# A change to a kernel

A Trainium2 kernel in raw Bass. Each change is traced through the code before it is run; then its result is given, and at the end why.

## The inputs

From the reference program:

~~~python
D_MODEL = 4096
BATCH = 1
SEQ = 256
DEPTH = 1
MLA_HEADS = 16
Q_LORA_RANK = 1024
KV_LORA_RANK = 512
QK_NOPE_DIM = 128
QK_ROPE_DIM = 64
QK_HEAD_DIM = QK_NOPE_DIM + QK_ROPE_DIM
V_HEAD_DIM = 128
MLA_WIDTH = MLA_HEADS * V_HEAD_DIM
ROPE_THETA = 10000.0
Q_BLOCK = 128
DIL_GROUPS = ((128, 1), (512, 4), (2048, 16))
N_DIL_GROUPS = 3
DSWA_HEADS_PER_GROUP = 8
DSWA_HEADS = N_DIL_GROUPS * DSWA_HEADS_PER_GROUP
DSWA_HEAD_DIM = 128
DSWA_QKV_WIDTH = DSWA_HEADS * DSWA_HEAD_DIM
DSWA_WIDTH = DSWA_HEADS_PER_GROUP * DSWA_HEAD_DIM
REL_BUCKETS = 32
REL_MAX_DISTANCE = 1024
DEEPNORM_ALPHA = (2.0 * DEPTH) ** 0.25
DEEPNORM_BETA = (8.0 * DEPTH) ** -0.25
LN_EPS = 1e-5
RMS_EPS = 1e-6
NEG_INF = -1e30
IN_SPLITS = (
    Q_LORA_RANK,
    KV_LORA_RANK + QK_ROPE_DIM,
    DSWA_QKV_WIDTH,
    DSWA_QKV_WIDTH,
    DSWA_QKV_WIDTH,
    MLA_WIDTH,
    DSWA_WIDTH,
    D_MODEL,
    D_MODEL,
)
IN_WIDTH = sum(IN_SPLITS)
DSWA_V_START = IN_OFFSETS[3]
~~~

The reference program's inputs, by name, type and shape:

~~~text
x: float32 [1, 256, 4096]
emb_ln_g: float32 [4096]
emb_ln_b: float32 [4096]
rel_bias: float32 [32, 24]
w_in: float32 [1, 4096, 22080]
q_a_norm_g: float32 [1, 1024]
w_q_b: float32 [1, 1024, 3072]
kv_a_norm_g: float32 [1, 512]
w_kv_b: float32 [1, 512, 4096]
w_o_mla: float32 [1, 2048, 4096]
w_o_dswa: float32 [1, 1024, 4096]
w_out: float32 [1, 4096, 4096]
ln_g: float32 [1, 4096]
ln_b: float32 [1, 4096]
~~~

## The kernel

This version passes the check below. Parts that the changes do not touch are left out, as marked.

~~~python
import numpy as np
from contextlib import ExitStack, contextmanager
import concourse.bass as bass
from concourse import mybir
F32 = mybir.dt.float32
F32R = mybir.dt.float32r
ALU = mybir.AluOpType
ACT = mybir.ActivationFunctionType
AX = mybir.AxisListType
P = 128
D = 4096
SEQ = 256
TT = SEQ // P
Q_RANK, KV_RANK = 1024, 512
MLA_HEADS, NOPE, ROPE, HD = 16, 128, 64, 128
QHD = NOPE + ROPE
MLA_W = MLA_HEADS * HD
GROUPS = ((128, 1), (512, 4), (2048, 16))
NG, GH = len(GROUPS), 8
# ... lines 20 to 34 left out
RES, LEN = 4, SEQ // 4
NDR, NDL = 2 * RES - 1, 2 * LEN - 1
ROWLEN = NDR * NDL
PITCH = 896
CW = 512
RING = 4
XPARTS = 4
AHEAD = 3
KT = D // P
QUAD = CW // HD
# ... lines 45 to 71 left out
        self.slots, self.kt, self.width, self.side = slots, kt, width, side
class Section:
    def __init__(self, name, turns, chunks):
        self.name, self.turns, self.chunks = name, turns, chunks
        self.per_slot, self.per_chunk = sum(c.slots for c in chunks), len(chunks)
def sections():
    def full(col, per, side, w="in"):
# ... lines 79 to 82 left out
    half = (KV_RANK + ROPE) // 2
# ... lines 84 to 118 left out
        s.slot0, s.chunk0 = slot, chunk
# ... lines 120 to 124 left out
SECTIONS, NSLOTS, NCHUNKS = sections()
SEC = {s.name: s for s in SECTIONS}
def at(i, per, base):
    return base if i is None else i * per + base
# ... lines 129 to 141 left out
class Steps:
    def __init__(self, engine, sem):
        self.engine, self.sem, self.n, self.i, self.per = engine, sem, 0, None, 0
    def enter(self, i, per):
        self.i, self.per, self.base = i, per, self.n
    def leave(self, turns_):
        if self.i is not None:
            assert self.n - self.base == self.per, (self.sem, self.n - self.base)
            self.n = self.base + self.per * turns_
            self.i = None
    def done(self, ins):
        ins.then_inc(self.sem, 1)
        self.n += 1
    def wait(self):
        self.engine.wait_ge(self.sem, at(self.i, self.per, self.n))
# ... lines 157 to 160 left out
def bias_dmas(head):
    return 2 * TT if head < QUAD else 2
def bias_arrivals(head):
    return 16 * sum(bias_dmas(n) for n in range(head + 1) if n % 2 == head % 2)
def program(nc, x, emb_g, emb_b, rel_bias, w_in, qa_g, w_qb, kva_g, w_kvb, w_om, w_od, w_out, ln_g, ln_b, out):
    ident_c = nc.inline_tensor(np.eye(P, dtype=np.float32), name="identity_const").ap()
# ... lines 167 to 172 stand in the diff
        base = (nc.sbuf_base + 31) // 32 * 32
        OPER = base
        RINGS = OPER + 64 * K
        R_A = RINGS + 48 * K
        R_B = R_A + 32 * K
        R_C = R_B + 16 * K
        SMALL = R_C + 32 * K
        def sb(name, at_, shape, dt=F32):
            return nc.alloc_sbuf_tensor_at(name, shape, dt, offset=at_).ap()
# ... lines 182 to 186 left out
        x_sb = sb("x_sb", R_A, [P, TT, D])
        am_hi = sb("am_hi", R_A, [P, MLA_HEADS, SEQ], F32R)
        am_lo = sb("am_lo", R_A + 16 * K, [P, MLA_HEADS, SEQ], F32R)
        resid = sb("resid", R_A, [P, TT, D])
        bucket_sb = sb("bucket_sb", R_B, [BUCKETS + NG, ROWLEN])
        rowsb = sb("rowsb", R_B + 4 * K, [NG * GH, PITCH])
        relb = sb("relb", R_B + 8 * K, [BUCKETS + NG, NG * GH])
        qa_hi = sb("qa_hi", R_B, [P, Q_RANK // P, SEQ], F32R)
        qa_lo = sb("qa_lo", R_B + 8 * K, [P, Q_RANK // P, SEQ], F32R)
        b_hi = sb("b_hi", R_B, [P, GH, SEQ], F32R)
# ... lines 197 to 202 stand in the diff
        qa_sb = sb("qa_sb", R_C + 24 * K, [P, TT, Q_RANK])
        q_sb = sb("q_sb", R_C + 24 * K, [P, TT, 2, QHD])
        v_sb = sb("v_sb", R_C + 27 * K, [P, TT, 2, HD])
        qnT = sb("qnT", R_C + 29 * K, [P, 2, SEQ])
        a_sb = sb("a_sb", R_C, [P, TT, CW])
        dv_sb = sb("dv_sb", R_C + 4 * K, [P, TT, CW])
        dqT = sb("dqT", R_C + 8 * K, [P, QUAD, SEQ])
        dkT = sb("dkT", R_C + 12 * K, [P, QUAD, SEQ])
# ... lines 211 to 218 stand in the diff
        rope_sb = sb("rope_sb", o + 512, [P, 2, TT, ROPE])
        kpeT = sb("kpeT", o + 1536, [ROPE, SEQ])
        NV = 2 * KT + Q_RANK // P + KV_RANK // P
        gains = sb("gains", o + 2560, [P, NV])
        stat = sb("stat", o + 2880, [P, 16])
# ... lines 224 to 228 left out
        TAIL = o + 3296
        vecs = sb("vecs", TAIL, [NV, P])
        bn = sb("bn", TAIL + 512, [P, TT, D // CW, 6])
        kva_sb = sb("kva_sb", TAIL + 1024, [P, TT, KV_RANK + ROPE])
        ropet = sb("ropet", TAIL + 6 * K, [P, TT, ROPE])
# ... lines 234 to 240 left out
        probsT = sb("probsT", TAIL + 8 * K, [P, 2, TT, SEQ])
        qrope = sb("qrope", R_C + 31 * K, [P, TT, 2, ROPE])
        bias_sb = sb("bias_sb", TAIL, [P, 2, TT * SEQ])
        s_sb = sb("s_sb", TAIL + 4 * K, [P, TT * SEQ])
        dprobs = sb("dprobs", TAIL + 6 * K, [P, TT * SEQ])
        dprobsT = sb("dprobsT", TAIL + 8 * K, [P, TT * SEQ])
# ... lines 247 to 253 stand in the diff
        BK = [ctx.enter_context(nc.psum_tensor(f"bank{n}", [P, CW], F32)) for n in range(4)]
        bA, bB, bC, bD = BK
        def sem(name):
            return ctx.enter_context(nc.semaphore(name))
        w_loaded = [sem(f"w_loaded{n}") for n in range(RING)]
        w_hi_ready, w_lo_ready, slot_done, acc_free = (sem(n) for n in ("w_hi_ready", "w_lo_ready", "slot_done", "acc_free"))
        x_loaded = [sem(f"x_loaded{n}") for n in range(XPARTS)]
        consts_loaded, bias_in = sem("consts_loaded"), sem("bias_in")
        vector_step, pool_step, sqrt_ready, var_ready = (sem(n) for n in ("vector_step", "pool_step", "sqrt_ready", "var_ready"))
        gains_ps, gains_ready = sem("gains_ps"), sem("gains_ready")
        z_ready, hT_ps, hT_hi, hT_val, hT_lo = (sem(n) for n in ("z_ready", "hT_ps", "hT_hi", "hT_val", "hT_lo"))
        rows_ps, rows_ready, rows_ready2, rows_stored = (sem(n) for n in ("rows_ps", "rows_ready", "rows_ready2", "rows_stored"))
        sumsq_ready, normed, nT_ps, nT_hi, nT_val, nT_lo = (sem(n) for n in ("sumsq_ready", "normed", "nT_ps", "nT_hi", "nT_val", "nT_lo"))
        kpe_roped, kpe_ps, kpeT_ready = sem("kpe_roped"), sem("kpe_ps"), sem("kpeT_ready")
        gate_sig = sem("gate_sig")
        (q_evac, q_roped, qnT_ps, qpT_ps, knT_ps, qnT_ready, qpT_ready, knT_ready, scores, negmax, probs_ready,
         probsT_ps, probsT0, probsT1, o_ps, gated_ready, gT_ps, am_hi_ready, am_lo_ready) = (
            sem(n) for n in ("q_evac", "q_roped", "qnT_ps", "qpT_ps", "knT_ps", "qnT_ready", "qpT_ready", "knT_ready",
                             "scores", "negmax", "probs_ready", "probsT_ps", "probsT0", "probsT1", "o_ps",
                             "gated_ready", "gT_ps", "am_hi_ready", "am_lo_ready"))
        (dT_ps, dTA_ready, dTB_ready, dscores, dnegmax, dprobs_ready, dprobsT_ps, dprobsT_ready, do_ps, do_ready,
         mdiff_ready, mexp_ready, mix_ready, bT_ps, b_hi_ready, b_lo_ready) = (
            sem(n) for n in ("dT_ps", "dTA_ready", "dTB_ready", "dscores", "dnegmax", "dprobs_ready", "dprobsT_ps",
# ... lines 277 to 286 stand in the diff
        left = {"h": (oper_hi, oper_lo), "qa": (qa_hi, qa_lo), "kva": (kva_hi, kva_lo), "am": (am_hi, am_lo),
                "b": (b_hi, b_lo)}
        block = ctx.enter_context(nc.Block())
        def tok(t):
            return slice(t * P, (t + 1) * P)
# ... lines 292 to 295 left out
        def wait_slot_done(engine, section, i, n):
            engine.wait_ge(slot_done, at(i, section.per_slot, section.slot0 + n + 1))
        def wait_before_rewrite(engine, semaphore, section, i, n):
            if i is not None or section.slot0 + n >= RING:
                engine.wait_ge(semaphore, at(i, section.per_slot, section.slot0 + n - RING + 1))
# ... lines 301 to 310 left out
        def _(sp):
            for n in range(XPARTS):
                cols = slice(n * D // XPARTS, (n + 1) * D // XPARTS)
                sp.dma_start(x_sb[0:LEN, :, cols], x_rows[0][:, :, cols]).then_inc(x_loaded[n], 16)
            for s in SECTIONS:
                with turns(sp, s) as i:
                    first = [c.col if i is None else sp.snap(i * c.per + c.col) for c in s.chunks]
                    bare = [m for c, _, j, m in slots_of(s) if i is not None and j == 0 and c.col == 0]
                    for c, ci, j, n in slots_of(s):
# ... lines 320 to 322 left out
                        cols = rows[:, bass.ds(first[ci], c.width)]
                        ring = w_raw[:, n % RING, 0:c.kt * c.width].rearrange("p (a n) -> p a n", a=c.kt)
                        sp.dma_start(ring, cols.rearrange("(a p) n -> p a n", p=P)).then_inc(w_loaded[n % RING], 16)
            for done, count, first, last in STORES:
                sp.wait_ge(y_done_v if done == "v" else y_done_p, count)
                cols = slice(first * CW, (last + 1) * CW)
# ... lines 329 to 332 left out
        def _(pe):
            def product(s, i, c, ci, j, n):
                if j == 0 and (i is not None or s.chunk0 + ci >= 2):
                    pe.wait_ge(acc_free, at(i, s.per_chunk, s.chunk0 + ci - 1))
                pe.wait_ge(w_lo_ready, at(i, s.per_slot, s.slot0 + n + 1))
                hi, lo = left[c.left]
                result = acc[(s.chunk0 + ci) % 2]
                for a in range(c.kt):
                    k = j * c.kt + a
                    first, last = k == 0, k == c.slots * c.kt - 1
# ... lines 343 to 349 left out
                ins.then_inc(slot_done, 1)
            def hT_pair(b):
# ... lines 352 to 359 left out
                ins.then_inc(hT_ps, 1)
            def before_hT(j):
                if j == 0:
                    for b in range(3):
                        hT_pair(b)
                elif j + 2 < KT // 2:
# ... lines 366 to 372 stand in the diff
                    ins = pe.matmul(bank[0:NG * GH, 0:w], relb[:, :], bucket_sb[:, n * half:n * half + w],
                                    start=True, stop=True)
                ins.then_inc(rows_ps, 1)
            def norm_pair(src, b, event):
# ... lines 377 to 384 left out
            def mla_side(step, unit1, head1, chunks):
                if step == 1:
                    pe.wait_ge(q_roped, unit1)
                    pe.wait_ge(acc_free, chunks)
# ... lines 389 to 442 left out
            def att(g, i, j, free):
                kw = SEQ if g == 0 else P
                head = lambda h: at(i, NG * QUAD, g * QUAD + h)
                for h in range(QUAD):
                    if j == 3 * h + 1:
                        bank = BK[h % 2]
                        if h == 0:
                            pe.wait_ge(dTA_ready, at(i, 2 * NG, 2 * g + 2))
                            pe.wait_ge(dTB_ready, at(i, 2 * NG, 2 * g + 2))
# ... lines 452 to 455 left out
                    if j == 3 * h + 3:
                        pe.wait_ge(dprobs_ready, head(h) + 1)
# ... lines 458 to 462 left out
                    if j == 3 * h + 4:
                        pe.wait_ge(dprobsT_ready, head(h) + 1)
                        if h == 0:
                            pe.wait_ge(acc_free, free)
                        for t in range(TT):
                            for kt in range(kw // P):
                                v = dv_sb[:, kt if g == 0 else t, h * HD:(h + 1) * HD]
                                ins = pe.matmul(bD[:, (h % 2) * SEQ + t * P:(h % 2) * SEQ + (t + 1) * P],
                                                dprobsT[:, kt * SEQ + t * P:kt * SEQ + (t + 1) * P], v,
# ... lines 472 to 478 stand in the diff
                        pe.wait_ge(rows_ready, 1)
                        pe.wait_ge(rows_ready2, 1)
                        pe.wait_ge(normed, 1)
                    if j in (6, 7):
                        norm_pair(kva_sb, j - 6, j - 6)
                    if j == 8:
                        pe.wait_ge(kpe_roped, 1)
# ... lines 486 to 488 left out
                elif c.side == "qa1":
                    if j == 6:
                        pe.wait_ge(normed, 2)
# ... lines 492 to 499 left out
                elif c.side[:2] in ("qT", "kT"):
                    if c.side[0] == "k" and j == 1:
                        pe.wait_ge(dTA_ready, at(i, 2 * NG, 2 * int(c.side[2]) + 1))
# ... lines 503 to 505 left out
                elif c.side == "mix" and j in (8, 9):
                    if j == 8:
                        pe.wait_ge(mix_ready, at(i, 1, 1))
# ... lines 509 to 513 left out
                elif c.side in ("yd", "yd_last") and j in (2, 3):
                    if j == 2:
                        pe.wait_ge(merged, at(i, 1, 1 if i is not None else 8))
                    for hh in range(2):
                        for t in range(TT):
                            f = 2 * (j - 2) + hh
# ... lines 520 to 526 stand in the diff
                    for c, ci, j, n in slots_of(s):
                        if c.side == "hT":
                            if j == 1:
                                pe.wait_ge(gains_ready, 1)
                            before_hT(j)
                        if s.name == "unit0" and j == 0:
                            pe.wait_ge(nT_lo, (Q_RANK + KV_RANK) // P)
                        if c.left == "am" and j == 0:
                            pe.wait_ge(am_lo_ready, MLA_HEADS // 2)
                        if c.left == "b" and j == 0:
                            pe.wait_ge(b_lo_ready, GH // 2)
                        if s.name == "out0":
                            pe.wait_ge(m_lo, j + 1)
                        product(s, i, c, ci, j, n)
# ... lines 541 to 555 stand in the diff
            def split_hi(s, i, c, n):
                act.wait_ge(w_loaded[n % RING], at(i, s.per_slot // RING * 16, ((s.slot0 + n) // RING + 1) * 16))
                wait_before_rewrite(act, slot_done, s, i, n)
                w = c.kt * c.width
                act.activation(w_hi[:, n % RING, 0:w], w_raw[:, n % RING, 0:w], ACT.Copy).then_inc(w_hi_ready, 1)
            def root(event):
                act.wait_ge(var_ready, event)
                act.activation(stat[:, 2:4], stat[:, 0:2], ACT.Sqrt).then_inc(sqrt_ready, 1)
            def hT_pair(b):
                act.wait_ge(hT_ps, b + 1)
                for a in range(2):
# ... lines 567 to 569 left out
                    act.activation(h_val[:, k % 4, :], BK[b % 4][:, a * SEQ:(a + 1) * SEQ], ACT.Identity,
                                   scale=gains[:, k:k + 1], bias=gains[:, KT + k:KT + k + 1]).then_inc(hT_val, 1)
            def sums_of_squares(src, width, event):
                for t in range(TT):
                    if event or t:
                        act.wait_ge(sumsq_ready, TT * event + t)
                    act.activation(junk[:, 0:width], src[:, t, 0:width], ACT.Square,
                                   accum_out=stat[:, 4 + t:5 + t]).then_inc(sumsq_ready, 1)
# ... lines 578 to 585 left out
            def mla_side(step, u1, h1, amd):
                if step == 1:
# ... lines 588 to 590 left out
                    act.activation(qpT[:, :, :].rearrange("p a b -> p (a b)"), bC[0:ROPE, :], ACT.Copy).then_inc(qpT_ready, 1)
# ... lines 592 to 617 left out
                        act.wait_ge(dprobsT_ps, n1)
                        w = kw // P * SEQ
                        act.activation(dprobsT[:, 0:w], bC[:, 0:w], ACT.Copy).then_inc(dprobsT_ready, 1)
            def side(s, i, c, ci, j, n):
# ... lines 622 to 628 stand in the diff
                elif c.side == "kva1":
                    if j == 1:
                        act.wait_ge(acc_free, 3)
                        sums_of_squares(kva_sb, KV_RANK, 0)
                    if j == 3:
                        root(2)
                    if j in (6, 7):
                        norm_val(2 * KT + Q_RANK // P, j - 6, j - 6)
                    if j == 8:
                        act.wait_ge(kpe_ps, 1)
                        act.activation(kpeT[:, :], bC[0:ROPE, 0:SEQ], ACT.Copy).then_inc(kpeT_ready, 1)
                elif c.side == "qa1":
                    if j == 1:
                        act.wait_ge(acc_free, 4)
                        sums_of_squares(qa_sb, Q_RANK, 1)
                    if j == 3:
                        root(3)
                    if 6 <= j < 10:
                        norm_val(2 * KT, j - 6, j - 4)
# ... lines 648 to 653 stand in the diff
                    step = j + 4 if c.side == "mla_kv" else j
                    unit = i if i is not None else MLA_HEADS // 2 - (1 if c.side == "mla_last" else 2)
                    heads = bass.ds(unit * 2, 2) if i is not None else slice(2 * unit, 2 * unit + 2)
                    mla_side(step, unit + 1, unit * 2 + 1, am_hi[:, heads, :])
                elif c.side[:2] in ("qT", "kT") and j == 1:
# ... lines 659 to 661 left out
                    act.wait_ge(dT_ps, at(i, 4 * NG, 2 * e + 1))
# ... lines 663 to 665 left out
                elif c.side == "mix":
# ... lines 667 to 669 left out
                    if j == 1:
                        act.wait_ge(mdiff_ready, at(i, 1, 1))
                        act.activation(wgt[:, :, :], wgt[:, :, :], ACT.Exp).then_inc(mexp_ready, 1)
                    if j in (8, 9):
                        act.wait_ge(bT_ps, at(i, 2, j - 7))
                        act.activation(b_hi[:, bass.ds(i * QUAD + 2 * (j - 8), 2), :], BK[j - 8][:, :].rearrange("p (a b) -> p a b", a=2),
                                       ACT.Copy).then_inc(b_hi_ready, 1)
                elif c.side in ("rm", "rd", "rd_split") and j == 0:
                    wait_slot_done(act, s, i, n - 1)
                    act.activation(sig_m if c.side == "rm" else sig_d, acc[(s.chunk0 + ci - 1) % 2][:, :, :],
                                   ACT.Sigmoid).then_inc(r_sig, 1)
                elif c.side == "rd_split" and 1 <= j:
                    if j == 1:
                        act.wait_ge(slot_done, s.slot0 + KT // 2)
                        act.wait_ge(mTB_ready, 7)
                    for b in (2 * (j - 1), 2 * (j - 1) + 1):
                        act.activation(oper_hi[:, 2 * b:2 * b + 2, :], mT[:, 2 * b:2 * b + 2, :], ACT.Copy).then_inc(m_hi, 1)
                elif c.side == "yd" and j == 2:
                    act.wait_ge(mT_ps, at(i, 2, 1))
                    act.activation(mT[:, bass.ds(i * 4, 2), :], bA[:, :].rearrange("p (a b) -> p a b", a=2), ACT.Copy).then_inc(mTA_ready, 1)
                elif c.side == "yd_last":
                    if j in (2, 3):
# ... lines 692 to 699 stand in the diff
            split_hi(SECTIONS[0], None, chunk_ahead(0, 0), 0)
            root(1)
            for n in range(1, AHEAD):
                split_hi(SECTIONS[0], None, chunk_ahead(0, n), n)
            for b in range(AHEAD):
                hT_pair(b)
            for si, s in enumerate(SECTIONS):
                with turns(act, s) as i:
                    for c, ci, j, n in slots_of(s):
# ... lines 709 to 715 stand in the diff
                    y = resid[:, t, n * CW:(n + 1) * CW]
                    ins = act.activation(y, y, ACT.Identity, scale=stat[:, 6 + t:7 + t], bias=stat[:, 8 + t:9 + t])
                ins.then_inc(z_out, 1)
        @block.vector
        def _(dve):
            steps = Steps(dve, vector_step)
            def split_lo(s, i, c, n):
                dve.wait_ge(w_hi_ready, at(i, s.per_slot, s.slot0 + n + 1))
                wait_before_rewrite(dve, slot_done, s, i, n)
                w = c.kt * c.width
                dve.tensor_tensor(w_lo[:, n % RING, 0:w], w_raw[:, n % RING, 0:w], w_hi[:, n % RING, 0:w].bitcast(F32),
                                  ALU.subtract).then_inc(w_lo_ready, 1)
            def after_root(event):
                dve.wait_ge(sqrt_ready, event)
                steps.done(dve.reciprocal(stat[:, 6:8], stat[:, 2:4]))
                steps.wait()
                steps.done(dve.tensor_tensor(stat[:, 2:4], stat[:, 6:8], stat[:, 6:8], ALU.mult))
                steps.wait()
                steps.done(dve.tensor_tensor(stat[:, 2:4], stat[:, 2:4], stat[:, 0:2], ALU.mult))
                steps.wait()
                steps.done(dve.tensor_scalar(stat[:, 2:4], stat[:, 2:4], -0.5, 1.5, ALU.mult, ALU.add))
                steps.wait()
                steps.done(dve.tensor_tensor(stat[:, 6:8], stat[:, 6:8], stat[:, 2:4], ALU.mult))
                steps.wait()
            def aggregate(partials):
                for t in range(TT):
                    ins = dve.bn_aggr(pair[:, t, :], partials[:, t, :, :].rearrange("p a b -> p (a b)"))
                steps.done(ins)
                steps.wait()
                dve.tensor_copy(stat[:, 4:6], pair[:, :, 0])
                dve.tensor_scalar(stat[:, 0:2], pair[:, :, 1], 1.0, LN_EPS, ALU.mult, ALU.add).then_inc(var_ready, 1)
# ... lines 747 to 750 left out
            def evacuate(s, i, n, pieces):
                wait_slot_done(dve, s, i, n - 1)
                for dst, src in pieces:
                    ins = dve.tensor_copy(dst, src)
                ins.then_inc(acc_free, 1)
# ... lines 756 to 818 left out
            def att(g, s, i, j):
                kw = SEQ if g == 0 else P
                for h in range(QUAD):
                    head = g * QUAD + h
# ... lines 823 to 827 left out
                for h in range(QUAD):
                    head = g * QUAD + h
                    n1 = at(i, NG * QUAD, head + 1)
                    if j == 3 * h + 1:
                        dve.wait_ge(dscores, n1)
                        dve.wait_ge(bias_loaded[head % 2], at(i, bias_arrivals(NG * QUAD - 2 + head % 2), bias_arrivals(head)))
# ... lines 834 to 841 left out
                        steps.wait()
                        m = m_sb[:, g, :].rearrange("p (t h) -> p t h", t=TT)[:, :, h]
                        steps.done(dve.tensor_reduce(m, y, AX.X, ALU.max))
                        steps.wait()
                        dve.tensor_scalar(stat[:, 8:10], m, -1.0, None, ALU.mult).then_inc(dnegmax, 1)
            def side(s, i, c, ci, j, n):
                prev = acc[(s.chunk0 + ci - 1) % 2]
                free1 = chunk_index(s, i, ci)
                if c.side == "hT":
                    if j in (1, 4):
                        z_block(2 if j == 1 else 3)
                    if 0 < j and j + 2 < KT // 2:
                        hT_pair(j + 2)
                elif c.side == "kva0":
# ... lines 856 to 865 stand in the diff
                        evacuate(s, i, n, [(kva_sb[:, :, half:2 * half], prev[:, :, 0:half])])
                    if j in (3, 4, 5):
# ... lines 868 to 875 stand in the diff
                    if j in (3, 4, 5):
# ... lines 877 to 883 stand in the diff
                    silu(gm_sb[:, :, k * CW:(k + 1) * CW], prev[:, :, :], k + 1)
                elif c.side == "gm3_kv" and j == 0:
                    evacuate_q(s, i, n)
                elif c.side in ("mla", "mla_kv", "mla_last"):
# ... lines 888 to 894 left out
                    cols = lambda first, w: bass.ds(i * 2 * w + first, w) if i is not None \
# ... lines 896 to 899 left out
                elif c.side[:2] in ("qT", "kT"):
# ... lines 901 to 904 left out
                    if j == 2:
                        dst = dqT if c.side[0] == "q" else dkT
                        dve.wait_ge(dT_ps, at(i, 4 * NG, 2 * e + 2))
                        dve.tensor_copy(dst[:, 2:4, :], bB[:, :].rearrange("p (a b) -> p a b", a=2)).then_inc(dTB_ready, 1)
# ... lines 909 to 914 left out
                elif c.side in ("rm", "rd", "rd_split"):
                    if j == 0:
                        dve.wait_ge(r_sig, at(i, 2, (1 if c.side == "rm" else 2) + (0 if i is not None else 14)))
                        dve.sem_inc(acc_free, 1)
                    elif c.side == "rd_split":
                        if j == 1:
                            dve.wait_ge(slot_done, s.slot0 + KT // 2)
                        for b in (2 * (j - 1), 2 * (j - 1) + 1):
                            dve.wait_ge(m_hi, b + 1)
                            dve.tensor_tensor(oper_lo[:, 2 * b:2 * b + 2, :], mT[:, 2 * b:2 * b + 2, :],
                                              oper_hi[:, 2 * b:2 * b + 2, :].bitcast(F32), ALU.subtract).then_inc(m_lo, 1)
                elif c.side == "ym" and j == 0:
                    wait_slot_done(dve, s, i, n - 1)
                    dve.tensor_tensor(ym, prev[:, :, :], sig_m, ALU.mult).then_inc(acc_free, 1)
                elif c.side in ("yd", "yd_last"):
                    if j == 0:
                        wait_slot_done(dve, s, i, n - 1)
                        dve.tensor_tensor(sig_d, prev[:, :, :], sig_d, ALU.mult).then_inc(acc_free, 1)
                        dve.wait_ge(acc_free, free1)
                        dve.tensor_tensor(ym, ym, sig_d, ALU.add).then_inc(merged, 1)
                    if c.side == "yd" and j == 3:
                        dve.wait_ge(mT_ps, at(i, 2, 2))
                        dve.tensor_copy(mT[:, bass.ds(i * 4 + 2, 2), :], bB[:, :].rearrange("p (a b) -> p a b", a=2)).then_inc(mTB_ready, 1)
                    if c.side == "yd_last" and j in (2, 3):
                        k = 28 + 2 * (j - 2)
# ... lines 940 to 966 stand in the diff
                                         op1=ALU.add).then_inc(acc_free, 1)
                dve.wait_ge(acc_free, at(i, blocks, SEC["out0"].chunk0 + block0 + 1))
                part = bass.ds(i * blocks + block0, 1) if i is not None else slice(block0, block0 + 1)
                for t in range(TT):
                    ins = dve.bn_stats(ybn[:, t, part, :].rearrange("p a b -> p (a b)"), resid[:, t, cols])
                steps.done(ins)
            def merge_groups(s, i, j, prev):
                if j == 0:
                    silu(gate_sb[:, :, :], prev[:, :, :], at(i, 1, 5))
                    steps.done(dve.tensor_tensor(big_m, m_sb[:, 0], m_sb[:, 1], ALU.max))
                    steps.wait()
                    steps.done(dve.tensor_tensor(big_m, big_m, m_sb[:, 2], ALU.max))
                    steps.wait()
# ... lines 980 to 982 left out
                elif j == 1:
                    dve.wait_ge(mexp_ready, at(i, 1, 1))
                    steps.done(dve.tensor_tensor(den_sb, den_sb, wgt, ALU.mult))
                    steps.wait()
                    steps.done(dve.tensor_tensor(big_m, den_sb[:, 0], den_sb[:, 1], ALU.add))
                    steps.wait()
                    steps.done(dve.tensor_tensor(big_m, big_m, den_sb[:, 2], ALU.add))
                    steps.wait()
                    steps.done(dve.reciprocal(big_m, big_m))
                    steps.wait()
# ... lines 993 to 995 left out
                    steps.wait()
# ... lines 997 to 1009 left out
                elif j in (8, 9):
                    dve.wait_ge(b_hi_ready, at(i, 2, j - 7))
                    heads = bass.ds(i * QUAD + 2 * (j - 8), 2)
                    dve.tensor_tensor(b_lo[:, heads, :], BK[j - 8][:, :].rearrange("p (a b) -> p a b", a=2),
                                      b_hi[:, heads, :].bitcast(F32), ALU.subtract).then_inc(b_lo_ready, 1)
            def z_block(n):
                W = D // 4
                for t in range(TT):
                    dve.tensor_scalar(x_sb[:, t, n * W:(n + 1) * W], x_sb[:, t, n * W:(n + 1) * W], stat[:, 4 + t:5 + t],
                                      stat[:, 6 + t:7 + t], ALU.subtract, ALU.mult).then_inc(z_ready, 1)
            for n in range(D // CW):
                dve.wait_ge(x_loaded[n * XPARTS * CW // D], 32)
# ... lines 1022 to 1024 left out
            steps.wait()
# ... lines 1026 to 1039 left out
                        side(s, i, c, ci, j, n)
                        if chunk_ahead(si, n + AHEAD):
                            split_lo(s, i, chunk_ahead(si, n + AHEAD), n + AHEAD)
                    steps.leave(s.turns)
            last = D // CW - 1
# ... lines 1045 to 1056 stand in the diff
                    steps.done(dve.scalar_tensor_tensor(out=resid[:, t, cols], in0=resid[:, t, cols], scalar=stat[:, 4 + t:5 + t],
                                                        in1=ln_g_row[:, cols], op0=ALU.subtract, op1=ALU.mult))
                steps.wait()
                for t in range(TT):
                    ins = dve.scalar_tensor_tensor(out=resid[:, t, cols], in0=resid[:, t, cols], scalar=stat[:, 6 + t:7 + t],
                                                   in1=ln_b_row[:, cols], op0=ALU.mult, op1=ALU.add)
                ins.then_inc(y_done_v, 1)
        @block.gpsimd
        def _(pool):
            steps = Steps(pool, pool_step)
            def rotate(v, tmp, done, shape):
                half = ROPE // 2
                if shape is None:
                    cos, sin = rope_sb[:, 0], rope_sb[:, 1]
                    a, b = (slice(None),) * 2 + (slice(0, half),), (slice(None),) * 2 + (slice(half, ROPE),)
                else:
                    cos, sin = (rope_sb[:, n].rearrange("p t (a d) -> p t a d", a=1).broadcast_to(shape) for n in range(2))
                    a, b = (slice(None),) * 3 + (slice(0, half),), (slice(None),) * 3 + (slice(half, ROPE),)
                pool.tensor_tensor(tmp[a], v[b], sin[a], ALU.mult)
                steps.done(pool.tensor_tensor(tmp[b], v[a], sin[b], ALU.mult))
                steps.wait()
                steps.done(pool.tensor_tensor(v, v, cos, ALU.mult))
                steps.wait()
                pool.tensor_tensor(v, v, tmp, ALU.add).then_inc(done, 1)
            def load_bias(quad, head):
                g, h = head // QUAD, head % QUAD
                b = head % 2
                first = (g * GH + quad * QUAD + h) * LEN * PITCH
# ... lines 1085 to 1087 left out
                for t in range(TT if g == 0 else 1):
                    n = RES if g == 0 else 2
                    for r in range(2):
                        dst = bias_sb[r * LEN:(r + 1) * LEN, b, t * SEQ:t * SEQ + n * LEN].rearrange("p (r k) -> p r k", r=n)
                        off = (RES - 1 - r - 2 * t) * NDL + LEN - 1
                        src = bass.AP(tensor=bias_rows_d.tensor, offset=first + off, ap=[[PITCH - 1, LEN], [NDL, n], [1, LEN]])
                        pool.dma_start(dst, src).then_inc(bias_loaded[b], 16)
            for k in range(KT):
# ... lines 1096 to 1109 stand in the diff
                    pool.wait_ge(acc_free, at(i, 2, chunks0))
                    rotate(q_sb[:, :, :, NOPE:QHD], qrope, q_roped, shape)
                if turns_ is None:
                    one(None)
                else:
                    with pool.Fori(0, turns_) as i:
                        steps.enter(i, POOL_STEPS["mla"])
                        one(i)
                    steps.leave(turns_)
            pool.wait_ge(am_lo_ready, MLA_HEADS // 2)
# ... lines 1120 to 1148 stand in the diff
                for t in range(TT):
                    steps.done(pool.tensor_tensor(resid[:, t, cols], resid[:, t, cols], ln_g_row[:, cols], ALU.mult))
                steps.wait()
                for t in range(TT):
                    ins = pool.tensor_tensor(resid[:, t, cols], resid[:, t, cols], ln_b_row[:, cols], ALU.add)
                ins.then_inc(y_done_p, 1)
# ... lines 1155 to 1170 left out
~~~

## The check

Each version is built for the chip and then run in the instruction-level simulator with its race detector on. The run must end, and the outputs must be finite and agree with the reference within bounds. A version can fail by a data race, a semaphore race, a deadlock, NaN or inf, wrong values, a read of memory that it has not written, or a refusal by the build. The simulator fills memory that was never written with NaN and refuses most reads of bytes that still belong to an earlier tile.

## Change 1, to the kernel above

~~~diff
--- before.py
+++ after.py
@@ -167,6 +167,7 @@
     rope_c = nc.inline_tensor(rope_table(), name="rope_const").ap()
     bucket_c = nc.inline_tensor(bucket_table(), name="bucket_const").ap()
     group_c = nc.inline_tensor(np.repeat(np.eye(NG, dtype=np.float32), GH, axis=1), name="group_const").ap()
+    h_kept = nc.dram_tensor("h_kept", (D // CW, P, TT, CW), F32).ap()
     bias_rows_d = nc.dram_tensor("bias_rows", (NG * GH, LEN, PITCH), F32).ap()
     with ExitStack() as ctx:
         K = 1024
@@ -197,6 +198,7 @@
         b_lo = sb("b_lo", R_B + 8 * K, [P, GH, SEQ], F32R)
         ln_g_row = sb("ln_g_row", R_B, [P, D])
         h_val = sb("h_val", R_C, [P, 4, SEQ])
+        emb_rows = sb("emb_rows", R_C + 4 * K, [P, 2, 2, CW])
         gm_sb = sb("gm_sb", R_C, [P, TT, MLA_W])
         kva_hi = sb("kva_hi", R_C + 16 * K, [P, KV_RANK // P, SEQ], F32R)
         kva_lo = sb("kva_lo", R_C + 20 * K, [P, KV_RANK // P, SEQ], F32R)
@@ -211,8 +213,6 @@
         o_sb = sb("o_sb", R_C + 16 * K, [P, NG, TT, QUAD, HD])
         gate_sb = sb("gate_sb", R_C + 28 * K, [P, TT, CW])
         mT = sb("mT", R_C, [P, KT, SEQ])
-        emb_g_row = sb("emb_g_row", R_C, [P, D])
-        emb_b_row = sb("emb_b_row", R_C + 16 * K, [P, D])
         ln_b_row = sb("ln_b_row", R_C, [P, D])
         o = SMALL
         ident = sb("ident", o, [P, P])
@@ -247,7 +247,6 @@
         sig_m = sb("sig_m", TAIL, [P, TT, CW])
         sig_d = sb("sig_d", TAIL + 4 * K, [P, TT, CW])
         ym = sb("ym", TAIL + 8 * K, [P, TT, CW])
-        xbn = sb("xbn", TAIL, [P, TT, D // CW, 6])
         ybn = sb("ybn", TAIL + 512, [P, TT, D // CW, 6])
         assert TAIL + 12 * K <= nc.sbuf_usable_end, (TAIL + 12 * K, nc.sbuf_usable_end)
         acc = [ctx.enter_context(nc.psum_tensor(f"acc{n}", [P, TT, CW], F32)) for n in range(2)]
@@ -277,10 +276,11 @@
                              "dprobsT_ready", "do_ps", "do_ready", "mdiff_ready", "mexp_ready", "mix_ready", "bT_ps",
                              "b_hi_ready", "b_lo_ready"))
         bias_loaded = [sem(f"bias_loaded{n}") for n in range(2)]
-        (r_sig, merged, mT_ps, mTA_ready, mTB_ready, m_hi, m_lo, m7_hi, x_again, emb_rows, xz_ready, h_ready,
-         ln_rows, ln_rows_b, shift_ready, z_out, y_done_v, y_done_p, stored) = (
-            sem(n) for n in ("r_sig", "merged", "mT_ps", "mTA_ready", "mTB_ready", "m_hi", "m_lo", "m7_hi", "x_again",
-                             "emb_rows", "xz_ready", "h_ready", "ln_rows", "ln_rows_b", "shift_ready", "z_out", "y_done_v", "y_done_p", "stored"))
+        (r_sig, merged, mT_ps, mTA_ready, mTB_ready, m_hi, m_lo, h_done, h_stored, ln_rows, ln_rows_b, shift_ready,
+         z_out, y_done_v, y_done_p, stored) = (
+            sem(n) for n in ("r_sig", "merged", "mT_ps", "mTA_ready", "mTB_ready", "m_hi", "m_lo", "h_done", "h_stored",
+                             "ln_rows", "ln_rows_b", "shift_ready", "z_out", "y_done_v", "y_done_p", "stored"))
+        emb_loaded, h_again = ([sem(f"{name}{n}") for n in range(2)] for name in ("emb_loaded", "h_again"))
         x_rows = x[0].rearrange("(l t r) d -> r l t d", t=TT, r=2)
         out_rows = out[0].rearrange("(l t r) d -> r l t d", t=TT, r=2)
         weights = {"in": w_in[0], "qb": w_qb[0], "kvb": w_kvb[0], "om": w_om[0], "od": w_od[0], "out": w_out[0]}
@@ -366,7 +366,7 @@
                     hT_pair(j + 2)
                 pe.wait_ge(hT_lo, 2 * j + 2)
             def bias_rows():
-                pe.wait_ge(bias_in, 48)
+                pe.wait_ge(bias_in, 64)
                 half = (ROWLEN + 1) // 2
                 for n, bank in ((0, bA), (1, bB)):
                     w = min(half, ROWLEN - n * half)
@@ -472,7 +472,7 @@
                                                 start=kt == 0, stop=kt == kw // P - 1)
                         ins.then_inc(do_ps, 1)
             def side(s, i, c, ci, j):
-                if c.side == "kva0" and j == 2:
+                if c.side == "qa0" and j == 2:
                     bias_rows()
                 elif c.side == "kva1":
                     if j == 6:
@@ -520,7 +520,7 @@
                             ins = pe.transpose(BK[j - 2][:, hh * SEQ + t * P:hh * SEQ + (t + 1) * P],
                                                ym[:, t, f * P:(f + 1) * P], ident)
                     ins.then_inc(mT_ps, 1)
-            pe.wait_ge(consts_loaded, 96)
+            pe.wait_ge(consts_loaded, 80)
             pe.transpose(bD[:, 0:NV], vecs[:, :], ident[0:NV, 0:NV]).then_inc(gains_ps, 1)
             for s in SECTIONS:
                 with turns(pe, s) as i:
@@ -541,15 +541,15 @@
                         side(s, i, c, ci, j)
         @block.scalar
         def _(act):
-            for n in range(XPARTS):
-                cols = slice(n * D // XPARTS, (n + 1) * D // XPARTS)
-                act.dma_start(x_sb[LEN:P, :, cols], x_rows[1][:, :, cols]).then_inc(x_loaded[n], 16)
             act.dma_start(vecs[0:KT, :], emb_g.rearrange("(k p) -> k p", p=P)).then_inc(consts_loaded, 16)
             act.dma_start(vecs[KT:2 * KT, :], emb_b.rearrange("(k p) -> k p", p=P)).then_inc(consts_loaded, 16)
             act.dma_start(vecs[2 * KT:2 * KT + 8, :], qa_g[0].rearrange("(k p) -> k p", p=P)).then_inc(consts_loaded, 16)
             act.dma_start(vecs[2 * KT + 8:NV, :], kva_g[0].rearrange("(k p) -> k p", p=P)).then_inc(consts_loaded, 16)
             act.dma_start(ident, ident_c).then_inc(consts_loaded, 16)
-            act.dma_start(rope_sb, rope_c).then_inc(consts_loaded, 16)
+            for n in range(XPARTS):
+                cols = slice(n * D // XPARTS, (n + 1) * D // XPARTS)
+                act.dma_start(x_sb[LEN:P, :, cols], x_rows[1][:, :, cols]).then_inc(x_loaded[n], 16)
+            act.dma_start(rope_sb, rope_c).then_inc(bias_in, 16)
             act.dma_start(relb[0:BUCKETS, :], rel_bias).then_inc(bias_in, 16)
             act.dma_start(relb[BUCKETS:BUCKETS + NG, :], group_c).then_inc(bias_in, 16)
             act.dma_start(bucket_sb[:, :], bucket_c).then_inc(bias_in, 16)
@@ -622,7 +622,7 @@
                 if c.side == "hT":
                     if 0 < j and j + 2 < KT // 2:
                         hT_pair(j + 2)
-                elif c.side == "kva0" and j == 2:
+                elif c.side == "qa0" and j == 2:
                     act.wait_ge(rows_ps, 1)
                     half = (ROWLEN + 1) // 2
                     act.activation(rowsb[:, 0:half], bA[0:NG * GH, 0:half], ACT.Copy).then_inc(rows_ready, 1)
@@ -648,6 +648,8 @@
                 elif c.side[:2] == "gm" and j == 0 and c.side != "gm3_kv":
                     wait_slot_done(act, s, i, n - 1)
                     k = int(c.side[2])
+                    if k == 0:
+                        act.wait_ge(h_stored, 16 * (D // CW))
                     act.activation(gm_sb[:, :, k * CW:(k + 1) * CW], acc[(s.chunk0 + ci - 1) % 2][:, :, :],
                                    ACT.Sigmoid).then_inc(gate_sig, 1)
                 elif c.side in ("mla", "mla_kv", "mla_last"):
@@ -692,8 +694,6 @@
                         act.wait_ge(mT_ps, 14 + j - 1)
                         k = 28 + 2 * (j - 2)
                         act.activation(oper_hi[:, k:k + 2, :], BK[j - 2][:, :].rearrange("p (a b) -> p a b", a=2), ACT.Copy).then_inc(m_hi, 1)
-                    if j == 12:
-                        root(4)
             act.wait_ge(gains_ps, 1)
             act.activation(gains[:, :], bD[:, 0:NV], ACT.Copy).then_inc(gains_ready, 1)
             act.wait_ge(gains_ready, 1)
@@ -709,7 +709,7 @@
                         side(s, i, c, ci, j, n)
                         if chunk_ahead(si, n + AHEAD):
                             split_hi(s, i, chunk_ahead(si, n + AHEAD), n + AHEAD)
-            root(5)
+            root(4)
             act.wait_ge(shift_ready, 1)
             for n in END_POOL:
                 for t in range(TT):
@@ -856,10 +856,6 @@
                     half = (KV_RANK + ROPE) // 2
                     if j == 0:
                         evacuate(s, i, n, [(kva_sb[:, :, 0:half], prev[:, :, 0:half])])
-                    if j == 2:
-                        half = (ROWLEN + 1) // 2
-                        dve.wait_ge(rows_ps, 1)
-                        dve.tensor_copy(rowsb[:, half:ROWLEN], bB[0:NG * GH, 0:ROWLEN - half]).then_inc(rows_ready2, 1)
                 elif c.side == "kva1":
                     half = (KV_RANK + ROPE) // 2
                     if j == 0:
@@ -868,8 +864,13 @@
                         scale_latent(kva_sb, KV_RANK, 1, j - 3)
                     if j in (6, 7):
                         norm_split(kva_hi, kva_lo, j - 6, j - 6)
-                elif c.side == "qa0" and j == 0:
-                    evacuate(s, i, n, [(qa_sb[:, :, 0:CW], prev[:, :, :])])
+                elif c.side == "qa0":
+                    if j == 0:
+                        evacuate(s, i, n, [(qa_sb[:, :, 0:CW], prev[:, :, :])])
+                    if j == 2:
+                        half = (ROWLEN + 1) // 2
+                        dve.wait_ge(rows_ps, 1)
+                        dve.tensor_copy(rowsb[:, half:ROWLEN], bB[0:NG * GH, 0:ROWLEN - half]).then_inc(rows_ready2, 1)
                 elif c.side == "qa1":
                     if j == 0:
                         evacuate(s, i, n, [(qa_sb[:, :, CW:2 * CW], prev[:, :, :])])
@@ -877,7 +878,7 @@
                         scale_latent(qa_sb, Q_RANK, 2, j - 3)
                     if 6 <= j < 10:
                         if j == 6:
-                            dve.wait_ge(rows_stored, 16 * NG)
+                            dve.wait_ge(rows_stored, 16 * NG * GH)
                         norm_split(qa_hi, qa_lo, j - 6, j - 4)
                 elif c.side in ("gm0", "gm1", "gm2", "gm3") and j == 0:
                     k = int(c.side[2])
@@ -940,27 +941,12 @@
                         dve.wait_ge(m_hi, 13 + j)
                         dve.tensor_tensor(oper_lo[:, k:k + 2, :], BK[j - 2][:, :].rearrange("p (a b) -> p a b", a=2),
                                           oper_hi[:, k:k + 2, :].bitcast(F32), ALU.subtract).then_inc(m_lo, 1)
-                    if c.side == "yd_last" and 8 <= j < 12:
-                        t = (j - 8) // 2
-                        dve.wait_ge(x_again, 32)
-                        for m in range(4 * (j % 2), 4 * (j % 2) + 4):
-                            ins = dve.bn_stats(xbn[:, t, m, :], resid[:, t, m * CW:(m + 1) * CW])
-                        steps.done(ins)
-                    if c.side == "yd_last" and j == 12:
-                        steps.wait()
-                        aggregate(xbn)
-                    if c.side == "yd_last" and j == 13:
-                        after_root(4)
-                    if c.side == "yd_last" and j in (14, 15):
-                        t = j - 14
-                        dve.tensor_scalar(resid[:, t, :], resid[:, t, :], stat[:, 4 + t:5 + t], stat[:, 6 + t:7 + t],
-                                          ALU.subtract, ALU.mult).then_inc(xz_ready, 1)
                 elif c.side[:3] == "fin" and j == 3:
                     residual(s, i, n - j, int(c.side[3]), prev)
             def residual(s, i, n, block0, prev):
                 dve.wait_ge(slot_done, at(i, s.per_slot, s.slot0 + n))
                 blocks = SEC["out"].per_chunk
-                dve.wait_ge(h_ready, at(i, blocks, block0 + 1))
+                dve.wait_ge(h_again[block0 % 2], at(i, 16, 16 * (block0 // 2 + 1)))
                 cols = bass.ds(i * (blocks * CW) + block0 * CW, CW) if i is not None else slice(block0 * CW, (block0 + 1) * CW)
                 y = resid[:, :, cols]
                 dve.scalar_tensor_tensor(out=y, in0=y, scalar=ALPHA, in1=prev[:, :, :], op0=ALU.mult,
@@ -1045,12 +1031,12 @@
             residual(SECTIONS[-1], None, KT // 2, last, acc[1])
             steps.wait()
             aggregate(ybn)
-            after_root(5)
+            after_root(4)
             steps.done(dve.tensor_tensor(stat[:, 8:10], stat[:, 4:6], stat[:, 6:8], ALU.mult))
             steps.wait()
             dve.tensor_scalar(stat[:, 8:10], stat[:, 8:10], -1.0, None, ALU.mult).then_inc(shift_ready, 1)
-            dve.wait_ge(ln_rows, 16)
-            dve.wait_ge(ln_rows_b, 16)
+            dve.wait_ge(ln_rows, 16 * (D // CW))
+            dve.wait_ge(ln_rows_b, 16 * (D // CW))
             for n in END_VECTOR:
                 cols = slice(n * CW, (n + 1) * CW)
                 for t in range(TT):
@@ -1096,14 +1082,40 @@
                 pool.wait_ge(hT_hi, k + 1)
                 pool.tensor_tensor(oper_lo[:, k, :], h_val[:, k % 4, :], oper_hi[:, k, :].bitcast(F32),
                                    ALU.subtract).then_inc(hT_lo, 1)
-            pool.wait_ge(rows_ready, 1)
-            pool.wait_ge(rows_ready2, 1)
-            for g in range(NG):
-                src = rowsb[g * GH:(g + 1) * GH, 0:ROWLEN].rearrange("p (a n) -> p a n", a=1).broadcast_to([GH, LEN, ROWLEN])
-                pool.dma_start(bias_rows_d[g * GH:(g + 1) * GH, :, 0:ROWLEN], src).then_inc(rows_stored, 16)
-            pool.wait_ge(normed, 1)
-            rotate(kva_sb[:, :, KV_RANK:KV_RANK + ROPE], ropet, kpe_roped, None)
-            pool.wait_ge(rows_stored, 16 * NG)
+            pool.wait_ge(hT_ps, KT // 2)
+            def keep_h(n):
+                cols = slice(n * CW, (n + 1) * CW)
+                g, b = emb_rows[:, n % 2, 0, :], emb_rows[:, n % 2, 1, :]
+                if n >= 2:
+                    pool.wait_ge(h_done, n - 1)
+                pool.dma_start(g, emb_g[cols].rearrange("(a n) -> a n", a=1).broadcast_to([P, CW])).then_inc(emb_loaded[n % 2], 16)
+                pool.dma_start(b, emb_b[cols].rearrange("(a n) -> a n", a=1).broadcast_to([P, CW])).then_inc(emb_loaded[n % 2], 16)
+                pool.wait_ge(emb_loaded[n % 2], 32 * (n // 2 + 1))
+                for t in range(TT):
+                    steps.done(pool.tensor_tensor(x_sb[:, t, cols], x_sb[:, t, cols], g, ALU.mult))
+                steps.wait()
+                for t in range(TT):
+                    ins = pool.tensor_tensor(x_sb[:, t, cols], x_sb[:, t, cols], b, ALU.add)
+                ins.then_inc(h_done, 1)
+                pool.wait_ge(h_done, n + 1)
+                pool.dma_start(h_kept[n], x_sb[:, :, cols]).then_inc(h_stored, 16)
+            for n in range(D // CW):
+                if n == 5:
+                    pool.wait_ge(normed, 1)
+                    rotate(kva_sb[:, :, KV_RANK:KV_RANK + ROPE], ropet, kpe_roped, None)
+                pool.wait_ge(slot_done, (17, 24, 31, 38, 45, 56, 63, 70)[n])
+                keep_h(n)
+                if n == 1:
+                    pool.wait_ge(rows_ready, 1)
+                    pool.wait_ge(rows_ready2, 1)
+                    pool.wait_ge(bias_in, 64)
+                if 1 <= n <= 4:
+                    for head in range(6 * (n - 1), 6 * n):
+                        first, count = (0, ROWLEN) if head < GH else ((RES - 2) * NDL, 3 * NDL)
+                        src = rowsb[head:head + 1, first:first + count].rearrange("p (a n) -> p a n", a=1)
+                        pool.dma_start(bias_rows_d[head:head + 1, :, first:first + count],
+                                       src.broadcast_to([1, LEN, count])).then_inc(rows_stored, 16)
+            pool.wait_ge(rows_stored, 16 * NG * GH)
             shape = [P, TT, 2, ROPE]
             for n, (turns_, chunks0) in enumerate(((None, SEC["unit0"].chunk0 + 1), (6, SEC["mla"].chunk0 + 1), (None, SEC["mla7"].chunk0 + 1))):
                 def one(i):
@@ -1120,29 +1132,19 @@
             for quad in range(GH // QUAD):
                 for head in range(NG * QUAD):
                     load_bias(quad, head)
-            merge7 = SEC["merge7"]
-            pool.wait_ge(slot_done, merge7.slot0 + merge7.chunks[0].slots + merge7.chunks[1].slots)
-            for r in range(2):
-                pool.dma_start(resid[r * LEN:(r + 1) * LEN, :, :], x_rows[r]).then_inc(x_again, 16)
-            pool.wait_ge(slot_done, merge7.slot0 + merge7.per_slot)
-            pool.dma_start(ln_g_row, ln_g[0:1, :].broadcast_to([P, D])).then_inc(ln_rows, 16)
+            first = SEC["out0"].slot0
             pool.wait_ge(m_lo, KT // 2 - 2)
-            pool.dma_start(emb_g_row, emb_g.rearrange("(a n) -> a n", a=1).broadcast_to([P, D])).then_inc(emb_rows, 16)
-            pool.dma_start(emb_b_row, emb_b.rearrange("(a n) -> a n", a=1).broadcast_to([P, D])).then_inc(emb_rows, 16)
-            pool.wait_ge(emb_rows, 32)
-            pool.wait_ge(xz_ready, TT)
+            pool.wait_ge(h_stored, 16 * (D // CW))
             for n in range(D // CW):
                 cols = slice(n * CW, (n + 1) * CW)
-                for t in range(TT):
-                    steps.done(pool.tensor_tensor(resid[:, t, cols], resid[:, t, cols], emb_g_row[:, cols], ALU.mult))
-                steps.wait()
-                for t in range(TT):
-                    ins = pool.tensor_tensor(resid[:, t, cols], resid[:, t, cols], emb_b_row[:, cols], ALU.add)
-                ins.then_inc(h_ready, 1)
-            pool.wait_ge(h_ready, D // CW)
-            pool.dma_start(ln_b_row, ln_b[0:1, :].broadcast_to([P, D])).then_inc(ln_rows_b, 16)
-            pool.wait_ge(ln_rows, 16)
-            pool.wait_ge(ln_rows_b, 16)
+                pool.wait_ge(slot_done, first + (KT // 2) * n)
+                pool.dma_start(resid[:, :, cols], h_kept[n]).then_inc(h_again[n % 2], 16)
+                pool.wait_ge(slot_done, first + (KT // 2) * n + 3)
+                pool.dma_start(ln_g_row[:, cols], ln_g[0:1, cols].broadcast_to([P, CW])).then_inc(ln_rows, 16)
+                pool.wait_ge(slot_done, first + (KT // 2) * n + 5)
+                pool.dma_start(ln_b_row[:, cols], ln_b[0:1, cols].broadcast_to([P, CW])).then_inc(ln_rows_b, 16)
+            pool.wait_ge(ln_rows, 16 * (D // CW))
+            pool.wait_ge(ln_rows_b, 16 * (D // CW))
             for a, n in enumerate(END_POOL):
                 cols = slice(n * CW, (n + 1) * CW)
                 pool.wait_ge(z_out, a + 1)
~~~

### Trace

1. The hunks, in order.
 - New DRAM `h_kept` (8,128,2,512).
 - New `emb_rows` at R_C+4K, 8 KiB per partition. `emb_g_row`, `emb_b_row` and `xbn` go.
 - Semaphores: five go; `h_done`, `h_stored`, `emb_loaded[2]` and `h_again[2]` come.
 - PE `bias_rows` waits `bias_in` 64 and moves from `kva0` to `qa0`; `consts_loaded` becomes 80.
 - ACT's x loads move behind the constants, and `rope_sb` counts on `bias_in`. The row copies on ACT and DVE move to `qa0`.
 - ACT `gm0` waits `h_stored`. Root 5 becomes 4, and the second normalisation of x leaves.
 - `residual` waits `h_again`. The `ln_rows` totals become 128 and `rows_stored` 384.
 - Pool gets `keep_h`, a row-store loop and an end loop.

2. Names and counts. The tuple has 16 targets and 16 strings. The old semaphore `emb_rows` is gone from it, so the buffer name is not overwritten. `consts_loaded` has four `vecs` DMAs plus `ident`: 5*16 = 80. `bias_in` has rope, two `relb` and bucket: 64. Both agree.

3. Is `rope_sb` still ordered before its readers? Pool executes `pool.wait_ge(bias_in, 64)` at n == 1, and the first `rotate` stands at n == 5. Later rotations follow on the same queue. This closes.

4. Chunk positions. `kva1` j 1 waits `acc_free` 3 and `qa1` waits 4, each after its own evacuation, so `kva1` is chunk 3, `qa1` chunk 4, and `kva0` and `qa0` are chunks 1 and 2 in some order. The hT chunk has 16 slots (`j + 2 < KT // 2`). Taking 16 per chunk, `kva1` holds slots 48–63 and `qa1` 64–79. The section table is left out.

5. Does moving `bias_rows` break the banks? It writes bA and bB at `qa0` j 2. The last hT pairs there were consumed before hT products finished, by `pe.wait_ge(hT_lo, 2 * j + 2)`. The next printed users, at `kva1` j 6, wait `rows_ready` and `rows_ready2`. DVE's copy at j 2 waits `rows_ps`, incremented after PE's product of that slot, whose weights were split three slots before. No cycle.

6. Can Pool stall PE? Trips: n=0 waits slot 17, n=1 slot 24 and then the rows (slot 19 or 35), n=2..4 slots 31, 38, 45. At n=5 `normed` and `rotate` come before the wait for 56. PE needs `kpe_roped` only in the side call after product j 8 (slot 56, count 57), and the earlier Pool waits need at most 45 plus DVE's `normed` from j 3–5. At `qa1` j 6 DVE waits `rows_stored`; all 24 DMAs were issued at n=1..4. n=7 waits 70, which is slots through `qa1` j 5. ACT's wait for `h_stored` 128 at `gm0` needs Pool through n=7, which nothing in `gm0` gates. No cycle.

7. Is x_sb safe to rewrite? Pool waits `hT_ps` 16, after which every transpose of z, and through it every `z_block` write, is past. In `keep_h` the multiplies are counted and waited before the adds, and the store waits `h_done` n+1. So SWDGE reads finished bytes. `am_hi` overlaps x_sb; its printed writer is ACT, which passed `h_stored` 128 at `gm0` beforehand, and each DMA's full 16 means landed data, as the Trainium skill's DMA page states. `am_lo` comes after `am_hi_ready`.

8. `emb_rows`. n=0 and 1 use separate halves; n=2 waits `h_done` 1, the end of trip 0; n=7 waits 6, the end of trip 5. `emb_loaded[0]` goes 32, 64, 96, 128, each waited before the next pair is issued. The bytes are R_C+4K..12K: `h_val` ends at 4K, `kva_hi` starts at 16K, and `gm_sb` writes only after `h_stored`. Where `junk` sits is not printed, so nothing rests on it.

9. Bias rows. For g ≥ 1 the store covers columns 254..634. The load reads column off − l + 127m + k: smallest 2*127+63−63 = 254, largest 3*127+63+127+63 = 634. It fits exactly. For g = 0 the range is 0..888 of 889. Heads 0–5, 6–11, 12–17, 18–23 make 24 DMAs, 384 counts. `rowsb[head:head+1]` is one partition, broadcast as a source, which a DMA may do.

10. Is `residual`'s wait met by another increment? acc parity is static, so `out` has an even number of chunks per turn. With two, block 2i+b needs 16i+16 on semaphore b, which is `at(i, 16, 16 * (block0 // 2 + 1))`. Block 6 needs 64 on [0], block 7 needs 64 on [1]. DMA n+2 shares a semaphore with n and is issued after `slot_done` first+16(n+2), the end of chunk n+1. In that chunk DVE passes block n's wait at j 3 before `split_lo` of slot j 6, without which PE cannot finish. So the increments are ordered after the wait.

11. Memory in the end loop. `resid` lies over am, read last by products before `out0`; `slot_done` ≥ first covers them. `ln_g_row` lies over `b_hi`/`b_lo`, also finished by then. `ln_b_row` lies over the first half of mT; mT is read by ACT and DVE in `rd_split` for b 0..13, and `m_lo` 14 follows both reads of b 13. `h_kept` is read after `h_stored` 128. The largest slot wait is first+112+5, below first+128.

12. Roots. Three earlier events use `var_ready` 1..3; `aggregate(ybn)` is now the fourth, matched by `root(4)` and `after_root(4)`. DVE's removed counted steps stood in `yd_last`, which is unrolled (its unit is a constant 28), and Pool's in its end loop, also unrolled, so no per-turn step total shifts. x_sb holds z in the same row layout as x, so z*g+b is the same h as before.

13. Weighing. No deadlock, race or wrong count follows from the printed lines. The riskiest new access is the reload on alternating `h_again` while DVE waits inside a loop; the order through `split_lo` and `slot_done` closes it. Hidden placements in R_C remain a small risk. The forecast is that the version will pass.

Verdict before the run: it passes the check (chance of passing: 82 in 100).

### Result

The version passed the check.

## Why change 1 passed

A near version failed with a data race:

~~~text
RaceCondition: Single-core race (core 0)
WRITE(gm_sb_68) without proper synchronization with prior op READ(emb_rows_67) which is Pool instruction #118, but this WRITE is only synchronized with Pool instructions through #100.
Prior Instruction I-15130 :  PL TensorTensor out=[dt.float32@x_sb_54_set+7680:[[8192, 128], [1, 512]]] in=[dt.float32@x_sb_54_set+7680:[[8192, 128], [1, 512]], dt.float32@emb_rows_67_set+1024:[[2048, 128], [1, 512]]] op=AluOpType.mult  update:S[pool_step]++1
[cut]
~~~

From that version to this one:

~~~diff
--- before.py
+++ after.py
@@ -649,4 +649,6 @@
                     wait_slot_done(act, s, i, n - 1)
                     k = int(c.side[2])
+                    if k == 0:
+                        act.wait_ge(h_stored, 16 * (D // CW))
                     act.activation(gm_sb[:, :, k * CW:(k + 1) * CW], acc[(s.chunk0 + ci - 1) % 2][:, :, :],
                                    ACT.Sigmoid).then_inc(gate_sig, 1)
~~~

`emb_rows` occupies R_C+4K to R_C+12K, and `gm_sb` starts at R_C and spans 16 KiB. The k = 0 sigmoid writes R_C to 2K and, for t = 1, 8K to 10K. That second range is exactly the g row of the odd half of `emb_rows`.

The last `keep_h` trip uses that half, and its only wait on the PE is for `slot_done` 70, while `gm0` otherwise waits only for `slot_done`, an increment of the PE. PE progress covers Pool only as far as the PE has waited for Pool's work, itself or through another engine that it waited for (the message says through #100), which does not reach the last trip's reads.

`act.wait_ge(h_stored, 16 * (D // CW))` supplies the order. The store of block 7 is issued after `pool.wait_ge(h_done, n + 1)`, which follows the multiplies and adds, so 128 implies that every read of `emb_rows` has ended. By the skill page on DMA, a full 16 means landed data.

The near version lacks only those two lines. Its message names the read at `x_sb` +7680, which is 4096 + 7*512 (n = 7, t = 1), with `emb_rows` +1024, the odd half's g row. It says the write was ordered through Pool #100 and not #118. The writing instruction is not printed; likely it is the k = 0 sigmoid. The deciding rule, that the later write needs a wait covering the read, comes from the message. The chip was not run.

The trace in hindsight. The forecast was right. Steps 7 and 8 decided it: "`gm_sb` writes only after `h_stored`", with the store issued after `h_done` n+1. Neither worked out the bytes that the k = 0 sigmoid shares with `emb_rows`, R_C+8K to 10K. Step 12 is false where it says "its unit is a constant 28": the code has `k = 28 + 2 * (j - 2)`, so 28 and 30; the step's conclusion, that no per-turn step total shifts, still holds. Step 4 rested on the unprinted section table, step 8 left `junk` open, and step 11 took the section order as given. The pass shows that the simulator met no fault over `junk` or the section order.

To carry over. When a new scratch buffer is laid over one that another engine fills later, compute the shared bytes and check that the later writer waits on a semaphore that implies the scratch reader's last access; here `slot_done` from the PE did not imply that Pool's last trip was done.
